# A change to a kernel

A Trainium2 kernel in Tile. Each change is traced through the code before it is run; then its result is given, and at the end why.

## The inputs

From the reference program:

~~~python
D_MODEL = 2048
BATCH = 1
SEQ = 256
DEPTH = 1
DEC_BATCH = 8
DEC_SEQ = 4
PAST_LEN = 2048
PAGE_SIZE = 128
D_CONV = D_MODEL // 2
CONV_A_WIDTH = 3
N_HEADS = 8
HEAD_DIM = 128
D_GDN = N_HEADS * HEAD_DIM
GDN_CONV_WIDTH = 4
CHUNK = 64
D_FF = 4 * D_MODEL
ALPHA = (2 * DEPTH) ** 0.25
BETA_INIT = (8 * DEPTH) ** -0.25
LN_EPS = 1e-5
NORM_EPS = 1e-6
SPLITS = (D_CONV, D_CONV, D_CONV, D_GDN, D_GDN, D_GDN, D_GDN, N_HEADS, N_HEADS, D_MODEL, D_MODEL)
D_PROJ = sum(SPLITS)
kernel_name = 'hybrid_shortconv_gdn_deepnorm_step'
_drawn_inputs = setup_inputs
def setup_inputs(seed: int = 0) -> dict:
    key = jax.random.key(seed)
    ks = jax.random.split(key, 24)
    f32 = jnp.float32
    nrm = lambda k, shape, s: jax.random.normal(k, shape, f32) * s
    col_scale = jnp.concatenate([
        jnp.ones((2 * D_CONV,), f32), jnp.full((D_CONV,), BETA_INIT, f32),
        jnp.ones((2 * D_GDN,), f32), jnp.full((D_GDN,), BETA_INIT, f32),
        jnp.ones((D_GDN + 2 * N_HEADS + 2 * D_MODEL,), f32)])
    dt = jnp.exp(jax.random.uniform(ks[5], (DEPTH, N_HEADS), f32, np.log(1e-3), np.log(1e-1)))
    return {
        'x_prompt': nrm(ks[0], (BATCH, SEQ, D_MODEL), 1.0),
        'x_sample': nrm(ks[1], (DEC_BATCH, DEC_SEQ, D_MODEL), 1.0),
        'state_conv_a': nrm(ks[2], (DEPTH, DEC_BATCH, CONV_A_WIDTH - 1, D_CONV), 1.0),
        'state_gdn_conv': nrm(ks[3], (DEPTH, DEC_BATCH, GDN_CONV_WIDTH - 1, 3 * D_GDN), 1.0),
        'state_gdn': nrm(ks[4], (DEPTH, DEC_BATCH, N_HEADS, HEAD_DIM, HEAD_DIM), 0.1),
        'w_in': nrm(ks[6], (DEPTH, D_MODEL, D_PROJ), D_MODEL ** -0.5) * col_scale,
        'conv_a_w': nrm(ks[7], (DEPTH, CONV_A_WIDTH, D_CONV), CONV_A_WIDTH ** -0.5),
        'gdn_conv_w': nrm(ks[8], (DEPTH, GDN_CONV_WIDTH, 3 * D_GDN), GDN_CONV_WIDTH ** -0.5),
        'a_log': jnp.log(jax.random.uniform(ks[9], (DEPTH, N_HEADS), f32, 1.0, 16.0)),
        'dt_bias': dt + jnp.log(-jnp.expm1(-dt)),
        'gdn_norm_w': 1.0 + nrm(ks[10], (DEPTH, HEAD_DIM), 0.02),
        'w_a_out': nrm(ks[11], (DEPTH, D_CONV, D_MODEL), BETA_INIT * D_CONV ** -0.5),
        'w_b_out': nrm(ks[12], (DEPTH, D_GDN, D_MODEL), BETA_INIT * D_GDN ** -0.5),
        'w_o': nrm(ks[13], (DEPTH, D_MODEL, D_MODEL), BETA_INIT * D_MODEL ** -0.5),
        'ln1_g': 1.0 + nrm(ks[14], (DEPTH, D_MODEL), 0.02),
        'ln1_b': nrm(ks[15], (DEPTH, D_MODEL), 0.02),
        'w_up': nrm(ks[16], (DEPTH, D_MODEL, D_FF), BETA_INIT * D_MODEL ** -0.5),
        'w_down': nrm(ks[17], (DEPTH, D_FF, D_MODEL), BETA_INIT * D_FF ** -0.5),
        'ln2_g': 1.0 + nrm(ks[18], (DEPTH, D_MODEL), 0.02),
        'ln2_b': nrm(ks[19], (DEPTH, D_MODEL), 0.02),
    }
def setup_inputs(seed=0):
    import zlib
    import numpy as np
    out = dict(_drawn_inputs(seed))
    spreads = {}
    factors = {'gdn_norm_w': 32.5, 'ln1_g': 7.372, 'ln1_b': 7.294, 'ln2_g': 8.091, 'ln2_b': 8.28}
    for name, (base, spread) in spreads.items():
        noise = np.random.default_rng([zlib.crc32(name.encode()), seed]).standard_normal(out[name].shape)
        drawn = base * np.exp(spread * noise) if base else spread * noise
        out[name] = __import__('jax').numpy.asarray(drawn.astype(out[name].dtype))
    for name, factor in factors.items():
        out[name] = (out[name] * factor).astype(out[name].dtype)
    return out
~~~

## The kernel

This version passes the check below. Parts that the changes do not touch are left out, as marked.

~~~python
from contextlib import ExitStack
import numpy as np
import concourse.bass as bass
import concourse.tile as tile
from concourse import mybir
from concourse._compat import with_exitstack
F32 = mybir.dt.float32
F32R = mybir.dt.float32r
I32 = mybir.dt.int32
AF = mybir.ActivationFunctionType
ALU = mybir.AluOpType
PSUM = bass.MemoryType.PSUM
P = 128
D = 2048
NP_ = 256
NS = 32
NT = NP_ + NS
NX = NT + 2
KT = D // P
H = 8
DFF = 8192
ALPHA = 2.0 ** 0.25
LN_EPS = 1e-5
NORM_EPS = 1e-6
INV_D = 1.0 / D
C_GB, C_GC, C_H, C_Q, C_K, C_V, C_Z, C_BA, C_MA, C_MB = (
    0, 1024, 2048, 3072, 4096, 5120, 6144, 7168, 7184, 9232)
GW = 256
KB = 4
AHEAD = 3
def _constants():
# ... lines 32 to 34 left out
    f["ident"] = k == m
    f["lcum"] = (k <= m) & (k // 64 == m // 64)
    f["lrem"] = (k > m) & (k // 64 == m // 64)
    f["ones"] = np.ones((P, P))
    f["hm"] = k // 64 == m // 64
# ... lines 40 to 48 left out
    inb = (ks >= 0) & (ks // 4 == mt // 4)
    f["lcums"] = inb & (ks <= mt)
    f["lrems"] = inb & (ks > mt)
    f["lsp"] = ks == mt
    same = k // 4 == m // 4
    f["l4"] = same & (k <= m)
    f["mbias4"] = np.where(same & (k <= m), 0.0, -1e30)
    f["mask1s"] = same & (k % 2 == 0) & (m == k + 1)
    f["sel"] = (k // 32) == (np.arange(8)[None, :] % 4)
    f["bm3"] = (ks >= 0) & (ks // 4 == np.arange(8)[None, :])
    f["bmask"] = (k % 32) // 4 == np.arange(8)[None, :]
    f["hmask"] = (k // 64) == np.arange(2)[None, :]
    offs, cols, o = {}, [], 0
    f["quart"] = (k % 32 == m % 32) * 0.25
    f["rowhi"] = np.isin(k, (0, 2, 3)) * 1.0
    f["rowlo"] = np.isin(k, (1, 4)) * 1.0
    early = ("lcum", "lrem", "lcums", "lrems", "lsp", "bm3", "hmask")
    late = ("quart", "rowhi", "rowlo")
    for n, a in [(n, a) for n, a in f.items() if n not in early + late] + [(n, f[n]) for n in early + late]:
        if n in (early[0], late[0]):
            offs["early" if n == early[0] else "late"] = o
        a = np.broadcast_to(np.asarray(a, np.float32), (P, a.shape[1]))
        offs[n] = (o, o + a.shape[1])
        o += a.shape[1]
        cols.append(a)
    fm = np.ascontiguousarray(np.concatenate(cols, 1), dtype=np.float32)
    g = {}
    j = k % 64
    for s in (8, 16, 32):
        g[s] = (j // (2 * s) == i // (2 * s)) & ((j // s) % 2 == 0) & ((i // s) % 2 == 1)
    g["s"] = same & ((k // 2) % 2 == 0) & ((m // 2) % 2 == 1)
    io, cols, o = {}, [], 0
    for n, a in g.items():
        io[n] = (o, o + a.shape[1])
        o += a.shape[1]
        cols.append(np.asarray(a, np.int32))
    im = np.ascontiguousarray(np.concatenate(cols, 1), dtype=np.int32)
    return fm, offs, im, io
CF, CF_AT, CI, CI_AT = _constants()
@with_exitstack
def hybrid_kernel(ctx: ExitStack, tc: tile.TileContext, A):
    nc = tc.nc
    ctx.enter_context(tc.manual_schedule())
    def pool(name, bufs=1, **kw):
        return ctx.enter_context(tc.tile_pool(name=name, bufs=bufs, **kw))
    cp = pool("cp")
    wp = pool("wp", 4)
    xp = pool("xp")
# ... lines 97 to 99 left out
    counter = [0]
    def nm(s):
        counter[0] += 1
        return f"{s}{counter[0]}"
    def gtile():
        n = nm("g")
        return gp.tile([P, 512], F32, tag="g", name=n)
    def bc(ap, n):
        sh = list(ap.shape)
        return ap.unsqueeze(len(sh)).to_broadcast(sh + [n])
    def bmid(ap, n):
        sh = list(ap.shape)
        return ap.unsqueeze(1).to_broadcast([sh[0], n] + sh[1:])
    act, dve, pe, gps, sp = nc.scalar, nc.vector, nc.tensor, nc.gpsimd, nc.sync
    def tt(out, a, b, op):
        dve.tensor_tensor(out=out, in0=a, in1=b, op=op)
    def stt(out, a, s, b, o0, o1):
        dve.scalar_tensor_tensor(out=out, in0=a, scalar=s, in1=b, op0=o0, op1=o1)
    MUL, ADD, SUB, MIN, MAX = ALU.mult, ALU.add, ALU.subtract, ALU.min, ALU.max
    w_in = A["w_in"][0]
    blocks = []
    def add_group(W, col0, row0, nk, acts, evac, width=NT):
        gi = dict(W=W, col0=col0, acts=acts, evac=evac, width=width)
        for j in range(nk // KB):
            blocks.append((gi, row0 + j * KB * P, j * KB, j == 0, j == nk // KB - 1))
    raw, his, los = {}, {}, {}
    due = {}
    fill = []
    def at(i, f):
        due.setdefault(i, []).append(f)
    def load(i):
        if i >= len(blocks):
            return
        gi, r0, k0, _, _ = blocks[i]
        t = wp.tile([P, KB, GW], F32, tag="raw", name=nm("raw"))
        sp.dma_start(t, gi["W"][r0:r0 + KB * P, gi["col0"]:gi["col0"] + GW]
                     .rearrange("(k p) c -> p k c", p=P))
        raw[i] = t
    def split_hi(i, step=KB):
        if i < len(blocks):
            his[i] = wp.tile([P, KB, GW], F32R, tag="hi", name=nm("hi"))
            for k in range(0, KB, step):
                act.copy(his[i][:, k:k + step], raw[i][:, k:k + step])
    def split_lo(i, step=KB):
        if i < len(blocks):
            los[i] = wp.tile([P, KB, GW], F32R, tag="lo", name=nm("lo"))
            r = raw.pop(i)
            for k in range(0, KB, step):
                tt(los[i][:, k:k + step], r[:, k:k + step], his[i][:, k:k + step], SUB)
    def matmuls(i):
        gi, r0, k0, first, last = blocks[i]
        if first:
            gi["ps"] = acp.tile([P, 2, 512], F32, tag="acc", name=nm("acc"))
# ... lines 153 to 156 left out
        for k in range(KB):
            for t in range(2):
# ... lines 159 to 163 left out
                en = last and k == KB - 1
                pe.matmul(o, wh, xh_, start=st, stop=False)
                pe.matmul(o, wh, xl_, start=False, stop=False)
                pe.matmul(o, wl, xh_, start=False, stop=en)
                if fill:
                    fill.pop(0)()
        if last:
            for n, f in enumerate(gi["evac"]):
                at(i + 1 + n, lambda f=f: f(ps))
    NE, NL = CF_AT["early"], CF_AT["late"]
    cf = cp.tile([P, NE], F32, name="cf")
    ci = cp.tile([P, CI.shape[1]], I32, name="ci")
    ao0 = ap_.tile([P, 2, H, NT], F32, tag="ao", name="ao0").rearrange("p a h t -> p (a h t)")
    cfe = ao0[:, 0:NL - NE]
    ph = {}
    def cst(n):
        a, b = CF_AT[n]
        if a >= NL:
            return ph["late"][:, a - NL:b - NL]
        return cf[:, a:b] if a < NE else cfe[:, a - NE:b - NE]
    def msk(n):
        a, b = CI_AT[n]
        return ci[:, a:b]
    ident = cst("ident")
    ones = cst("ones")
    xh = xp.tile([P, KT, NT], F32R, tag="XH", name="xh")
    xl = xp.tile([P, KT, NT], F32R, tag="XL", name="xl")
    hw = cp.tile([P, 24, 28], F32, name="hw")
    hwa = cp.tile([P, 8, 19], F32, name="hwa")
    lnp = cp.tile([P, 33], F32, name="lnp")
    wbar = ao0[:, 1024:1024 + 16 * KT].rearrange("p (k c) -> p k c", c=16)
    arow = cp.tile([P, 2, 8], F32, name="arow")
    epsc = cp.tile([P, 3], F32, name="epsc")
    stB = cp.tile([P, 24, 27], F32, name="stB")
    stA = cp.tile([P, 8, 18], F32, name="stA")
    gd = {}
    acts_x = lambda: (xh, xl)
    hooks = {}
    def conv_evac(sec, G, p):
        def piece(t):
            hh = 2 * p + t
            ti = sec * 8 + 4 * G + hh
            tl = {}
            def f(ps):
                gpool = gd["pool"]
                w1 = gpool.tile([P, 640], F32, tag="w1", name=nm("w1"), bufs=2)
                pad, cv = w1[:, 0:320], w1[:, 320:640]
                tl["cv"] = cv
                sm = pad[:, 259:315].rearrange("p (b s) -> p b s", s=7)
                gps.memset(pad[:, 0:3], 0.0)
                gps.tensor_copy(sm[:, :, 0:3], hw[:, ti, 0:24].rearrange("p (b j) -> p b j", j=3))
                act.copy(pad[:, 3:259], ps[:, t, 0:NP_])
                act.copy(sm[:, :, 3:7], ps[:, t, NP_:NT].rearrange("p (b s) -> p b s", s=4))
                c = cv[:, 0:312]
                dve.tensor_scalar(out=c, in0=pad[:, 0:312], scalar1=hw[:, ti, 24:25], scalar2=None, op0=MUL)
                for j in range(1, 4):
                    stt(c, pad[:, j:j + 312], hw[:, ti, 24 + j:25 + j], c, MUL, ADD)
                gps.tensor_copy(stB[:, ti, :].rearrange("p (g j) -> p g j", j=3),
                                pad[:, 256:319].rearrange("p (g s) -> p g s", s=7)[:, :, 0:3])
            def f2(ps):
                cv = tl["cv"]
                cs = cv[:, 259:315].rearrange("p (b s) -> p b s", s=7)[:, :, 0:4]
                if sec == 2:
                    act.activation(gd["v", G][:, hh // 2, :, hh % 2, :],
                                   cv[:, 0:NP_].rearrange("p (c x) -> p c x", c=4), AF.Silu)
                    act.activation(gd["vs", G][:, hh], cs, AF.Silu)
                else:
                    side_ = hh % 2 if sec == 1 else 1 - hh % 2
                    act.activation(gd["kq", G][:, hh, :, side_, :],
                                   cv[:, 0:NP_].rearrange("p (c x) -> p c x", c=4), AF.Silu)
                    act.activation(gd["kqs", G][:, 1 - sec, hh], cs, AF.Silu)
            return f, f2
        (a0, a1), (b0, b1) = piece(0), piece(1)
        def last(ps):
            a1(ps)
            b1(ps)
        return [a0, b0, last]
    mark = {}
    for G in range(2):
# ... lines 243 to 247 left out
    def h_evac(p):
        def f(ps):
            hs = gd["pool"].tile([P, 2, NT], F32, tag="hs", name=nm("hs"))
            act.copy(hs, ps[:, :, 0:NT])
            gd["hs"] = hs
        return [f]
    def gc_evac(p):
        def f(ps):
            pool_ = gd["pool"]
            pc, cc = (pool_.tile([P, 640], F32, tag="w1", name=nm("w1"), bufs=2).rearrange("p (t c) -> p t c", t=2)
                      for _ in range(2))
            gd["pc"], gd["cc"] = pc, cc
            hs = gd["hs"]
            gps.memset(pc[:, :, 0:2], 0.0)
            tt(pc[:, :, 2:258], ps[:, :, 0:NP_], hs[:, :, 0:NP_], MUL)
            for t in range(2):
                sm = pc[:, t, 258:306].rearrange("p (b s) -> p b s", s=6)
                gps.tensor_copy(sm[:, :, 0:2], hwa[:, 2 * p + t, 0:16].rearrange("p (b j) -> p b j", j=2))
                tt(sm[:, :, 2:6], ps[:, t, NP_:NT].rearrange("p (b s) -> p b s", s=4),
                   hs[:, t, NP_:NT].rearrange("p (b s) -> p b s", s=4), MUL)
        def f2(ps):
            pc, cc = gd["pc"], gd["cc"]
            for t in range(2):
                ti = 2 * p + t
                c = cc[:, t, 0:304]
                dve.tensor_scalar(out=c, in0=pc[:, t, 0:304], scalar1=hwa[:, ti, 16:17], scalar2=None, op0=MUL)
                for j in range(1, 3):
                    stt(c, pc[:, t, j:j + 304], hwa[:, ti, 16 + j:17 + j], c, MUL, ADD)
                gps.tensor_copy(stA[:, ti, :].rearrange("p (g j) -> p g j", j=2),
                                pc[:, t, 256:310].rearrange("p (g s) -> p g s", s=6)[:, :, 0:2])
        return [f, f2]
    def gb_evac(p):
        def f(ps):
            cc = gd["cc"]
            tt(gd["ao"][:, 0, 2 * p:2 * p + 2, 0:NP_], ps[:, :, 0:NP_], cc[:, :, 0:NP_], MUL)
            for t in range(2):
                tt(gd["ao"][:, 0, 2 * p + t, NP_:NT].rearrange("p (b s) -> p b s", s=4),
                   ps[:, t, NP_:NT].rearrange("p (b s) -> p b s", s=4),
                   cc[:, t, 258:306].rearrange("p (b s) -> p b s", s=6)[:, :, 0:4], MUL)
        return [f]
# ... lines 288 to 292 left out
    def z_evac(p):
        def f(ps):
            sz = gd["pool"].tile([P, 2, NT], F32, tag="hs", name=nm("sz"))
            act.activation(sz, ps[:, :, 0:NT], AF.Silu)
            o = gd["ao"][:, 1, 2 * p:2 * p + 2, :]
            stt(o, sz, lnp[:, 32:33], o, MUL, MUL)
        return [f]
# ... lines 300 to 303 left out
    def sig_evac(ps):
        sg = ph["pool"].tile([P, 2, NT], F32, tag="sg", name=nm("sg"), bufs=2)
        act.activation(sg, ps[:, :, 0:NT], AF.Sigmoid)
        ph["sg"] = sg
    def ya_evac(p):
        def f(ps):
            tt(ph["mg"][:, 2 * p:2 * p + 2, :], ps[:, :, 0:NT], ph["sg"], MUL)
        return [f]
    def yb_evac(p):
        def f(ps):
            if p == 0:
                ph["mh"] = ph["pool"].tile([P, KT, NT], F32R, tag="R1", name="mh")
                ph["ml"] = ph["pool"].tile([P, KT, NT], F32R, tag="R2", name="ml")
            s = slice(2 * p, 2 * p + 2)
            t = ph["pool"].tile([P, 2, NT], F32, tag="yt", name=nm("yt"), bufs=2)
            tt(t, ps[:, :, 0:NT], ph["sg"], MUL)
            tt(t, t, ph["mg"][:, s, :], ADD)
            act.copy(ph["mh"][:, s, :], t)
            tt(ph["ml"][:, s, :], t, ph["mh"][:, s, :], SUB)
        return [f]
# ... lines 324 to 329 left out
    def wo_evac(p):
        q = slice(2 * p, 2 * p + 2)
        def resid(ps):
            pl = ph["pool"]
            if p == 0:
                ph["dl"] = pl.tile([P, KT, NX], F32R, tag="R3", name="dl")
                ph["dh"] = pl.tile([P, KT, NX], F32R, tag="R4", name="dh")
                t = ap_.tile([P, 2, H, NT], F32, tag="ao", name="lns").rearrange("p a h t -> p (a h) t")
# ... lines 338 to 343 left out
            ph["s"] = pl.tile([P, 2, NT], F32, tag="yt", name=nm("s"), bufs=2)
# ... lines 345 to 349 left out
        def shift(ps):
            cps = gtile()
            dd = ph["s"]
            pe.matmul(cps[:, 0:NT], ones, dd[:, 0, :], start=True, stop=False)
            pe.matmul(cps[:, 0:NT], ones, dd[:, 1, :], start=False, stop=True)
            act.mul(ph["c"], cps[:, 0:NT], 1.0 / 256)
            tt(dd, dd, bmid(ph["c"], 2), SUB)
        def scaled(ps):
            dd, qa, da = ph["s"], ph["qa"], ph["da"]
            sd = ph["pool"].tile([P, 2, NT], F32, tag="sg", name=nm("sd"), bufs=2)
            for u in range(2):
                k = 2 * p + u
                dve.tensor_scalar(out=sd[:, u, :], in0=dd[:, u, :], scalar1=lnp[:, k:k + 1], scalar2=None, op0=MUL)
            act.copy(ph["dh"][:, q, 0:NT], sd)
            tt(ph["dl"][:, q, 0:NT], sd, ph["dh"][:, q, 0:NT], SUB)
        def sums(ps):
            dd, qa, da = ph["s"], ph["qa"], ph["da"]
            if p == 0:
                act.activation(qa, dd, AF.Square)
                act.copy(da, dd)
            else:
                s2 = ph["pool"].tile([P, 2, NT], F32, tag="sg", name=nm("sq"), bufs=2)
                act.activation(s2, dd, AF.Square)
                tt(da, da, dd, ADD)
                tt(qa, qa, s2, ADD)
        def both(*fs):
            def f(ps):
                for g in fs:
                    g(ps)
            return f
# ... lines 380 to 384 left out
    def norms(ps):
# ... lines 386 to 398 left out
        ph["acc"] = ph["pool"].tile([P, KT, NT], F32, tag="R1", name="acc")
    def residual1(p):
        tl = {}
        def f():
            _, _, av, nb = ph["ln"]
            q = slice(2 * p, 2 * p + 2)
            t = ph["pool"].tile([P, 2, NT], F32, tag="yt", name=nm("x1"), bufs=2)
            tt(t, ph["dh"][:, q, 0:NT], ph["dl"][:, q, 0:NT], ADD)
            tt(t, t, bmid(av, 2), MUL)
            for u in range(2):
                k = 2 * p + u
                stt(t[:, u, :], nb, lnp[:, k:k + 1], t[:, u, :], MUL, ADD)
            tl["t"] = t
        def f2():
            for u in range(2):
                k = 2 * p + u
                act.activation(ph["acc"][:, k, :], tl["t"][:, u, :], AF.Identity, bias=lnp[:, 16 + k:17 + k],
                               scale=ALPHA)
# ... lines 417 to 419 left out
    def up_evac(c, p):
        tl = {}
        def f(ps):
            pl = ph["pool"]
            _, _, av, nb = ph["ln"]
            if p == 0:
                ph["hh"] = xp.tile([P, KT, NT], F32R, tag="XH", name=nm("hh"))
                ph["hl"] = xp.tile([P, KT, NT], F32R, tag="XL", name=nm("hl"))
            s = slice(2 * p, 2 * p + 2)
            r = pl.tile([P, 2, NT], F32, tag="sg", name=nm("r"), bufs=2)
            q = pl.tile([P, 2, NT], F32, tag="yt", name=nm("r2"), bufs=2)
            w = pl.tile([P, 2, 2], F32, tag="w2", name=nm("w2"), bufs=2)
# ... lines 432 to 438 left out
        def f2(ps):
            s = slice(2 * p, 2 * p + 2)
            act.copy(ph["hh"][:, s, :], tl["q"])
            tt(ph["hl"][:, s, :], tl["q"], ph["hh"][:, s, :], SUB)
        return [f, f2]
    def down_evac(c, p):
        def f(ps):
            a = ph["acc"][:, 2 * p:2 * p + 2, :]
            tt(a, a, ps[:, :, 0:NT], ADD)
# ... lines 448 to 453 left out
            def rest(ps):
                for _ in hold:
                    for _ in _:
                        pass
                if p < 5:
                    tail_rows(p - 1)
            return [f, lambda ps: hold.extend(filter(None, [out_tiles(p, ps)])), rest]
        return [f]
    def tail_consts():
        g3 = ph["pool"].tile([P, KT, NT], F32, tag="R2", name="g3").rearrange("p k t -> p (k t)")
# ... lines 464 to 474 left out
    def tail_tiles():
        pl = ph["pool"]
        g4 = pl.tile([P, D + 256], F32R, tag="R4", name="g4")
        ph["m5"], ph["st5"] = g4[0:5, 0:D], g4[0:5, D:D + 256]
        r5 = pl.tile([P, KT * NX], F32, tag="R3", name="r5")
        ph["r5"] = r5[:, 0:2 * D].rearrange("p (a c) -> p a c", a=2)
        ph["Ys"], ph["cs"] = ph["r5"][:, 1, 0:512], ph["r5"][:, 1, 512:768]
        ph["bn"] = r5[:, 4096:4288].rearrange("p (b k s) -> p b k s", b=2, k=16)
        ph["bns"] = r5[:, 4288:4312].rearrange("p (k s) -> p k s", k=4)
        ph["sm"] = r5[:, 4320:4352]
        sp.dma_start(r5[0:3, 0:D], A["ln2_g"].to_broadcast([3, D]))
        sp.dma_start(r5[3:5, 0:D], A["ln2_b"].to_broadcast([2, D]))
    def tail_rows(n):
        c = slice(512 * n, 512 * n + 512)
        r5, m5 = ph["r5"], ph["m5"][:, c]
        raw_, lo = r5[0:5, 0, c], r5[0:5, 1, 1536:2048]
        act.copy(m5, raw_)
        tt(lo, raw_, m5, SUB)
        dve.tensor_scalar(out=m5, in0=m5, scalar1=cst("rowhi")[0:5, 0:1], scalar2=None, op0=MUL)
        stt(m5, lo, cst("rowlo")[0:5, 0:1], m5, MUL, ADD)
    def out_tiles(p, ps):
        if p == 0:
            ph["Y"] = ap_.tile([P, 2, D], F32, tag="ao", name="Y")
# ... lines 498 to 509 left out
        def scaled():
            for u in range(2):
                c = slice(256 * p + P * u, 256 * p + P * u + P)
                tt(Y[:, :, c], gv[u], bmid(ph["g2"][:, c], 2), MUL)
# ... lines 514 to 517 left out
        def sample():
            g2 = gtile()[:, 0:P]
            pe.transpose(g2, cs, ident)
            yield
            dve.bn_stats(out=ph["bns"][:, w, :], in_=g2)
            tt(Ys[:, w * P:(w + 1) * P], g2, ph["gs"][:, w * P:(w + 1) * P], MUL)
# ... lines 524 to 530 left out
    def final():
# ... lines 532 to 535 left out
        R = ph["pool"].tile([P, 2, 5], F32R, tag="mv", name="R")
# ... lines 537 to 555 left out
        def prepare(i):
            if i < 8:
                b, n = units[i]
                rank1[i] = gtile()
                pe.matmul(rank1[i], ph["st5"][:, b * P:(b + 1) * P], ph["m5"][:, 512 * n:512 * n + 512],
                          start=True, stop=True)
        prepare(1)
        rank1[0] = t0
        for i, (b, n) in enumerate(units):
# ... lines 565 to 572 left out
                if (b, n) == (0, 1):
                    pq = gtile()
                    pe.matmul(pq[:, 0:2], cst("quart"), mq, start=True, stop=True)
                    act.copy(me, pq[:, 0:2])
                if (b, n) == (0, 2):
                    stt(vs_, me[:, 0:1], me[:, 0:1], me[:, 1:2], MUL, SUB)
                    act.activation(ds, vs_, AF.Sqrt, bias=epsc[:, 0:1], scale=-1.0)
                if (b, n) == (0, 3):
                    dve.reciprocal(out=qs, in_=ds)
                    stt(ts, me[:, 0:1], -1.0, qs, MUL, MUL)
                    act.mul(ph["gs"], ph["gs"], ts)
                    gps.tensor_tensor(out=ph["gs"], in0=ph["gs"], in1=ph["bs"], op=ADD)
                if (b, n) == (1, 2):
                    stt(Ys, Ys, qs, ph["gs"], MUL, ADD)
# ... lines 587 to 597 left out
    tx_cm = tc.tile_pool(name="tx", bufs=1)
    tx = tx_cm.__enter__()
    warm = tx.tile([P, 512], mybir.dt.bfloat16, name="warm")
# ... lines 601 to 604 left out
    xr = [tx.tile([P, 3, 512], F32, name=f"xr{i}") for i in range(4)]
# ... lines 606 to 608 left out
    for i in range(4):
        c = slice(512 * i, 512 * i + 512)
        sp.dma_start(xr[i][:, 0:2, :], xpr[:, :, c])
        sp.dma_start(xr[i][0:NS, 2, :], xsr[:, c])
# ... lines 613 to 616 left out
    hwr = tx.tile([112, 768], F32, name="hwr")
    har = tx.tile([76, 256], F32, name="har")
    for g in range(4):
        c, c2 = slice(768 * g, 768 * g + 768), slice(256 * g, 256 * g + 256)
        gps.dma_start(hwr[28 * g:28 * g + 24, :], A["state_gdn_conv"][0].rearrange("b j c -> (b j) c")[:, c])
        gps.dma_start(hwr[28 * g + 24:28 * g + 28, :], A["gdn_conv_w"][0][:, c])
        gps.dma_start(har[19 * g:19 * g + 16, :], A["state_conv_a"][0].rearrange("b j c -> (b j) c")[:, c2])
        gps.dma_start(har[19 * g + 16:19 * g + 19, :], A["conv_a_w"][0][:, c2])
    lnr = tx.tile([33, P], F32, name="lnr")
    sp.dma_start(lnr[0:16, :], A["ln1_g"].rearrange("o (k p) -> (o k) p", p=P))
# ... lines 627 to 630 left out
    sp.dma_start(arow[:, 1, :], A["dt_bias"].to_broadcast([P, 8]))
    gps.memset(epsc[:, 0:1], LN_EPS)
    gps.memset(epsc[:, 1:2], NORM_EPS)
    gps.memset(epsc[:, 2:3], 1.28e-10)
    def x_tile(k):
        i, kk = k // 4, k % 4
        g = gtile()
        for b in range(2):
            pe.transpose(g[:, b * P:(b + 1) * P], xr[i][:, b, kk * P:(kk + 1) * P], ident)
        pe.transpose(g[:, NP_:NT], xr[i][0:NS, 2, kk * P:(kk + 1) * P], ident[0:NS, 0:NS])
        act.copy(xh[:, k, :], g[:, 0:NT])
        tt(xl[:, k, :], g[:, 0:NT], xh[:, k, :], SUB)
    def hist_tiles():
        g = gtile()
        for u in range(4):
            pe.transpose(g[:, u * 112:u * 112 + 112], hwr[:, u * P:(u + 1) * P], ident[0:112, 0:112])
        g2 = gtile()
        for u in range(2):
            pe.transpose(g2[:, u * 112:u * 112 + 112], hwr[:, (4 + u) * P:(5 + u) * P], ident[0:112, 0:112])
            pe.transpose(g2[:, 224 + u * 76:300 + u * 76], har[:, u * P:(u + 1) * P], ident[0:76, 0:76])
        pe.transpose(g2[:, 376:409], lnr, ident[0:33, 0:33])
        hv = hw.rearrange("p (g u) c -> p u g c", u=6)
        act.copy(hv[:, 0:4], g[:, 0:448].rearrange("p (u g c) -> p u g c", u=4, g=4))
        act.copy(hv[:, 4:6], g2[:, 0:224].rearrange("p (u g c) -> p u g c", u=2, g=4))
        act.copy(hwa.rearrange("p (g u) c -> p u g c", u=2),
                 g2[:, 224:376].rearrange("p (u g c) -> p u g c", u=2, g=4))
        act.copy(lnp, g2[:, 376:409])
    G_ = {}
    def gates():
        wba = gd["pool"].tile([P, KT, 32], F32R, tag="S0", name="wba")
        act.copy(wba[:, :, 0:16], wbar)
        tt(wba[:, :, 16:32], wbar, wba[:, :, 0:16], SUB)
        for _ in range(3):
            yield
        gb = gtile()
        for u, xx in enumerate((xh, xl)):
            for k in range(KT):
                pe.matmul(gb[0:32, 0:NT], wba[:, k, :], xx[:, k, :],
                          start=(k == 0 and u == 0), stop=(k == KT - 1 and u == 1))
            yield
        ba = gd["pool"].tile([P, 2, NT], F32, tag="hs", name="ba")[0:32, 0, :]
        act.copy(ba, gb[0:32, 0:NT])
        yield
        gt = gtile()
        for t, c in enumerate((0, 128, 160)):
            pe.transpose(gt[:, t * 32:t * 32 + 32], ba[:, c:c + P], ident[0:32, 0:32])
        bt = cp.tile([P, 3, 32], F32, name="bt")
        bs = cp.tile([P, 3, 16], F32, name="bs")
# ... lines 679 to 681 left out
        be = cp.tile([P, 3, 2, 8], F32, name="be")
        beta, g = be[:, :, 0, :], be[:, :, 1, :]
        act.activation(beta, bs[:, :, 0:8], AF.Sigmoid)
        u = cp.tile([P, 3, 8], F32, name="gu")
        e = cp.tile([P, 3, 8], F32, name="ge")
        w = cp.tile([P, 3, 8], F32, name="gw")
        ea = cp.tile([P, 8], F32, name="gea")
        tt(u, bs[:, :, 8:16], bmid(arow[:, 1, :], 3), ADD)
        stt(e, u, -1.0, u, MUL, MIN)
        act.activation(e, e, AF.Exp)
        act.activation(ea, arow[:, 0, :], AF.Exp)
        dve.tensor_scalar(out=w, in0=e, scalar1=1.0, scalar2=None, op0=ADD)
        stt(e, w, 1.0, e, SUB, SUB)
        act.activation(w, w, AF.Ln)
        tt(w, w, e, SUB)
        stt(w, u, 0.0, w, MAX, ADD)
        stt(g, w, -1.0, bmid(ea, 3), MUL, MUL)
        g2 = cp.tile([P, 2, 8, 2], F32, name="g2")
        tt(g2, bc(g[:, 0:2, :], 2), cst("hmask").unsqueeze(1).unsqueeze(1).to_broadcast([P, 2, 8, 2]), MUL)
        gm = cp.tile([P, 8, 8], F32, name="gm")
        tt(gm, bmid(g[:, 2, :], 8), bc(cst("bm3"), 8), MUL)
        yield
        yield
        q = gtile()
        gp_ = g[:, 0:2, :]
        pe.matmul(q[:, 0:16], cst("lcum"), gp_, start=True, stop=True)
        pe.matmul(q[:, 16:32], cst("lrem"), gp_, start=True, stop=True)
        pe.matmul(q[:, 32:64], ones, g2.rearrange("p a b c -> p (a b c)"), start=True, stop=True)
        pe.matmul(q[:, 64:128], ones, gm.rearrange("p a b -> p (a b)"), start=True, stop=True)
        pe.matmul(q[:, 128:136], cst("lcums"), g[:, 2, :], start=True, stop=True)
        pe.matmul(q[:, 136:144], cst("lrems"), g[:, 2, :], start=True, stop=True)
        pe.matmul(q[:, 144:160], cst("lsp"), be[:, 2, :, :], start=True, stop=True)
        ge = cp.tile([P, 96], F32, name="gexp")
        qt = cp.tile([P, 6, 2, 8], F32, name="qt")
# ... lines 716 to 720 left out
        gpt = cp.tile([P, 6, 4, 4], F32, name="gpt")
        gsw = cp.tile([P, 4, 4], F32, name="gsw")
# ... lines 723 to 725 left out
        for half in range(2):
            src = slice(64 * half, 64 * half + 64)
            for par in range(2):
                gps.tensor_copy(gv[64 * par:64 * par + 64, half], qv[src, par])
                gps.tensor_copy(gw[64 - 64 * par:128 - 64 * par, half], qv[src, par, 0])
        s4 = cp.tile([P, 4, 8], F32, name="s4")
        s1 = cp.tile([P, 4, 2], F32, name="s1")
        tt(s4, q[:, 128:160].rearrange("p (q h) -> p q h", h=8), bmid(cst("sel"), 4), MUL)
        dve.tensor_reduce(out=s1.rearrange("p a b -> p (a b)"), in_=s4.rearrange("p q (g h) -> p (q g) h", h=4),
                          axis=mybir.AxisListType.X, op=ADD)
        sx = cp.tile([P, 4, 2], F32, name="sx")
        act.activation(sx[:, 0:2, :], s1[:, 0:2, :], AF.Exp)
        dve.tensor_scalar(out=sx[:, 2, :], in0=sx[:, 0, :], scalar1=-1.0, scalar2=None, op0=MUL)
        dve.tensor_scalar(out=sx[:, 3, :], in0=s1[:, 0, :], scalar1=-1.0, scalar2=None, op0=MUL)
        G_.update(eg=gpt[:, 0], kd=gpt[:, 1], ngc=gpt[:, 2], neg=gpt[:, 3], beta=gpt[:, 4], g=gpt[:, 5], egs=gsw,
                  egl=ge[:, 0:32].rearrange("p (b h c) -> p b h c", b=2, c=2),
                  egls=ge[:, 32:96].rearrange("p (b h) -> p b h", b=8),
                  s_g=s1[:, 3, :], s_beta=s1[:, 2, :], s_eg=sx[:, 0, :], s_kd=sx[:, 1, :],
                  s_neg=sx[:, 2, :], s_ngc=sx[:, 3, :])
        yield
    def gdn(G):
        pl = gd["pool"]
        hs = slice(4 * G, 4 * G + 4)
        pr = slice(2 * G, 2 * G + 2)
        kq, kqs, vf, vfs = gd["kq", G], gd["kqs", G], gd["v", G], gd["vs", G]
        S0 = pl.tile([P, 4, 8, P], F32, tag="S0", name=nm("S0"))
        for hh in range(4):
            gps.dma_start(S0[:, hh], A["state_gdn"][0, :, 4 * G + hh].rearrange("b d e -> d b e"))
        def T(shape, tag):
            return pl.tile(shape, F32, tag=tag, name=nm(tag))
        def qc(ap):
            return ap.rearrange("p c r -> p (c r)")
# ... lines 758 to 766 left out
        gl = T([P, 4, 2, 64], "gl")
# ... lines 768 to 793 left out
        kds = T([P, P], "kds")
# ... lines 795 to 814 left out
        tt(sc[:, 0:1], G_["s_kd"][:, G:G + 1], srk, MUL)
        tt(sc[:, 1:2], G_["s_beta"][:, G:G + 1], srk, MUL)
        stt(sc[:, 2:3], sc[:, 1:2], -1.0, srk, MUL, MUL)
        E = T([P, 4, 2, 64], "E")
        tt(E, gr.rearrange("p (c r x) -> p c r x", c=4, r=2), bc(G_["ngc"][:, :, pr], 64), ADD)
        Ef = E.rearrange("p c r x -> p (c r) x")
        tt(Ef, Ef, bmid(cst("mbias"), 8), ADD)
        yield
        act.activation(Ef, Ef, AF.Exp)
        act.mul(kds, kds, sc[:, 0:1])
        kdf = kdec.rearrange("p c r x -> p (c r) x")
        tt(kdf, kdf, bc(qc(kdr), P), MUL)
        yield
        kkp, kqp = gtile(), gtile()
        for c in range(4):
            for hh in range(4):
# ... lines 831 to 834 left out
                pe.matmul(kqp[rows[par], q:q + 64], ks_, kq[:, hh, c, 1 - par, :], start=True, stop=True)
        nM = T([P, 8, 64], "gl")
        xt = T([P, 2, 8, 64], "xt")
        X, Tm = xt[:, 0], xt[:, 1]
        U = T([P, 8, 64], "U")
        tt(nM, Ef, bc(qc(nbr), 64), MUL)
        tt(nM, kkp.rearrange("p (q c) -> p q c", c=64), nM, MUL)
        tt(Ef, Ef, bc(rn[:, 0:8], 64), MUL)
        for par in range(2):
            tt(aT[rows[par], :, 64 - 64 * par:128 - 64 * par],
# ... lines 845 to 850 left out
        t8 = sqr[:, 128:192].rearrange("p (q j) -> p q j", q=8)
        i8 = cst("i8")
        tt(Tm, nM, bmid(cst("mask8"), 8), MUL)
        dve.tensor_reduce(out=n8, in_=Tm.rearrange("p q (b j) -> p q j b", b=8), axis=mybir.AxisListType.X, op=ADD)
        tt(n8, n8, bmid(cst("i8u"), 8), MUL)
        tt(n8, n8, bmid(i8, 8), ADD)
        tt(X.rearrange("p q (k j) -> p q k j", k=8), n8.unsqueeze(2).to_broadcast([P, 8, 8, 8]),
           i8.unsqueeze(1).unsqueeze(3).to_broadcast([P, 8, 8, 8]), MUL)
        kso = T([P, 2, P], "kso")
        pk = gtile()
        def states_of(hh):
            for u in range(2):
                gps.tensor_copy(kqm[:, 32 * u:32 * u + 544].rearrange("p (b x) -> p b x", x=68)[:, :, 0:4],
                                kqs[:, u, hh])
            o = pk[64 * (hh % 2):64 * (hh % 2) + 64, (hh // 2) * P:(hh // 2) * P + P]
            for b in range(8):
                pe.matmul(o, kqm[:, 64 * b:64 * b + 64], S0[:, hh, b, :], start=(b == 0), stop=(b == 7))
            for u in range(2):
                act.copy(kso[32 * hh:32 * hh + 32, u, :], o[32 * u:32 * u + 32, :])
        def pairs(out, a, b):
            for q in range(8):
                for par in range(2):
                    r = rows[par]
                    pe.matmul(out[r, q * 64:q * 64 + 64], a[r, q, :], b[r, q, :], start=True, stop=True)
# ... lines 875 to 877 left out
        n88 = gtile()
        pe.matmul(n88, cst("bo8"), X.rearrange("p q c -> p (q c)"), start=True, stop=True)
        nb = n88.rearrange("p (q k j) -> p q k j", q=8, k=8)
        dve.tensor_copy(u8, bmid(i8, 8))
        for j in range(1, 8):
            tt(t8[:, :, 0:j + 1], u8[:, :, 0:j + 1], nb[:, :, 0:j + 1, j], MUL)
            dve.tensor_reduce(out=u8[:, :, j], in_=t8[:, :, 0:j + 1], axis=mybir.AxisListType.X, op=ADD)
        tt(U.rearrange("p q (b j) -> p q b j", b=8), u8.unsqueeze(2).to_broadcast([P, 8, 8, 8]),
           cst("mask8").rearrange("p (b j) -> p b j", b=8).unsqueeze(1).to_broadcast([P, 8, 8, 8]), MUL)
        dve.transpose(out=Tf, in_=Uf)
        for _ in range(3):
            yield
        for s in (8, 16, 32):
            px = gtile()
            pairs(px, nM, Tm)
            act.copy(X, px.rearrange("p (q c) -> p q c", c=64))
            yield
            pq = gtile()
            pairs(pq, X, U)
            dve.copy_predicated(U, bmid(msk(s), 8), pq.rearrange("p (q c) -> p q c", c=64))
            if s < 32:
                dve.transpose(out=Tf, in_=Uf)
            states_of({8: 1, 16: 2, 32: 3}[s])
            yield
        for par in range(2):
            act.copy(U128[rows[par], :, 64 * par:64 * par + 64], U[rows[par]])
        osm = T([P, P], "osm")
        done = []
        def sample():
            sp1 = gtile()
            pe.matmul(sp1[:, 0:128], kst, kst, start=True, stop=True)
            pe.matmul(sp1[:, 128:256], kst, qst, start=True, stop=True)
            pe.matmul(sp1[:, 256:384], G_["s_g"][:, G:G + 1].to_broadcast([P, P]), cst("l4"), start=True, stop=True)
            pe.transpose(sp1[:, 384:512], vfs.rearrange("p h b t -> p (h b t)"), ident)
            nMs = T([P, P], "nMs")
            aTs = T([P, P], "aTs")
            Us = T([P, P], "Us")
            stt(Es, sp1[:, 256:384], G_["s_ngc"][:, G:G + 1], cst("mbias4"), ADD, ADD)
            act.activation(Es, Es, AF.Exp)
            vs = T([P, P], "vs")
            act.mul(vs, sp1[:, 384:512], snk)
            stt(nMs, sp1[:, 0:128], sc[:, 2:3], Es, MUL, MUL)
            stt(aTs, sp1[:, 128:256], srk, Es, MUL, MUL)
            tt(Us, nMs, cst("mask1s"), MUL)
            tt(Us, Us, ident, ADD)
            dve.transpose(out=Ts, in_=Us)
            yield
            yield
            pxs = gtile()
            pe.matmul(pxs[:, 0:P], nMs, Ts, start=True, stop=True)
            act.copy(Xs, pxs[:, 0:P])
            stt(vs, kso[:, 0, :], G_["s_neg"][:, G:G + 1], vs, MUL, ADD)
            act.mul(osm, kso[:, 1, :], G_["s_eg"][:, G:G + 1])
            yield
            pqs = gtile()
            pe.matmul(pqs[:, 0:P], Xs, Us, start=True, stop=True)
            dve.copy_predicated(Us, msk("s"), pqs[:, 0:P])
            yield
            pv_ = gtile()
            pe.matmul(pv_[:, 0:P], Us, vs, start=True, stop=True)
            vns = T([P, P], "vns")
            act.mul(vns, pv_[:, 0:P], sc[:, 1:2])
            yield
            po = gtile()
            pe.matmul(po[:, 0:P], aTs, vns, start=True, stop=True)
            tt(osm, osm, po[:, 0:P], ADD)
            done.append(1)
            kdx = pl.tile([P, 2, P], F32R, tag="kdx", name=nm("kdx"))
            vnx = pl.tile([P, 2, P], F32R, tag="kso", name=nm("vnx"))
            for w, src in ((kdx, kds), (vnx, vns)):
                act.copy(w[:, 0, :], src)
                tt(w[:, 1, :], src, w[:, 0, :], SUB)
            vm = []
            for u, tag in enumerate(("vmh", "vml")):
                vm.append(pl.tile([P, 8, P], F32R, tag=tag, name=nm(tag)))
                yield
                gps.tensor_tensor(out=vm[u], in0=bmid(vnx[:, u, :], 8), in1=bc(cst("bmask"), P), op=MUL)
            yield
            for hh in range(4):
                for j in range(2):
                    pn = gtile()
                    r = slice(32 * hh, 32 * hh + 32)
                    w = slice(4 * j, 4 * j + 4)
                    pe.matmul(pn, kdx[r, 0, :], vm[0][r, w, :], start=True, stop=False)
                    pe.matmul(pn, kdx[r, 0, :], vm[1][r, w, :], start=False, stop=False)
                    pe.matmul(pn, kdx[r, 1, :], vm[0][r, w, :], start=False, stop=True)
                    for b in range(4):
                        bb = 4 * j + b
                        stt(S0[:, hh, bb, :], S0[:, hh, bb, :], G_["egls"][:, bb, 4 * G + hh:4 * G + hh + 1],
                            pn[:, b * P:(b + 1) * P], MUL, ADD)
                    yield
                gps.dma_start(A["new_gdn_sample"][0, :, 4 * G + hh].rearrange("b d e -> d b e"), S0[:, hh])
        while cur[0] < mark["kqv_end", G] + 3:
            yield
        aux.append(sample())
        v = T([P, 4, 2, P], "v")
        for u in range(2):
            vt = gtile()
            for w in range(4):
                pe.transpose(vt[:, w * P:(w + 1) * P], vf[:, w % 2, 2 * u + w // 2].rearrange("p a x -> p (a x)"), ident)
            tt(v[:, 2 * u:2 * u + 2].rearrange("p c r x -> p (c r) x"), vt.rearrange("p (q x) -> p q x", q=4),
               bc(nr[:, 4 * u:4 * u + 4], P), MUL)
        yield
        S = T([P, 4, P], "E")
        o = T([P, 4, 2, P], "xt")
        for c in range(4):
            blk, half = c // 2, c % 2
            if c:
# ... lines 986 to 989 left out
                for hh in range(4):
                    r = rows[hh % 2]
                    stt(v[r, c, hh // 2, :], p1[r, hh, :], G_["neg"][r, c, 2 * G + hh // 2:2 * G + hh // 2 + 1],
                        v[r, c, hh // 2, :], MUL, ADD)
                for par in range(2):
                    r = rows[1 - par]
                    tt(o[r, c], p1[r, par::2, :], bc(G_["egs"][r, c, pr], P), MUL)
                yield
            p2 = gtile()
            for p in range(2):
                pe.matmul(p2[:, p * P:(p + 1) * P], U128[:, 2 * c + p, :], v[:, c, p, :], start=True, stop=True)
            tt(v[:, c], p2[:, 0:256].rearrange("p (r x) -> p r x", r=2), bc(brk[:, c, :], P), MUL)
            yield
            p3, p4 = [gtile()[:, 0:256].rearrange("p (h c) -> p h c", h=2) for _ in range(2)], gtile()
# ... lines 1004 to 1014 left out
            else:
                for hh in range(4):
                    stt(S[:, hh, :], S[:, hh, :], G_["egl"][:, blk, 4 * G + hh, half:half + 1],
                        p3[hh % 2][:, hh // 2, :], MUL, ADD)
                tt(o[:, c], o[:, c], p4v, ADD)
            yield
        gps.dma_start(A["new_gdn_prompt"][0, 0, hs].rearrange("h d e -> d h e"), S)
        while not done:
            yield
        so = T([P, 9], "so")
        of = o.rearrange("p c r x -> p (c r) x")
# ... lines 1026 to 1032 left out
        stt(so, so, 1.0 / P, sq9, MUL, ADD)
        act.activation(so, so, AF.Sqrt, bias=epsc[:, 2:3])
        dve.reciprocal(out=so, in_=so)
        tt(of, of, bc(so[:, 0:8], P), MUL)
        act.mul(osm, osm, so[:, 8:9])
        yield
        yield
        for u in range(2):
            pt = gtile()
            for w in range(4):
                pe.transpose(pt[:, w * P:(w + 1) * P], of[:, 4 * u + w, :], ident)
            pv = pt.rearrange("p (c r s x) -> p s c r x", c=2, r=2, s=2)
            for par in range(2):
                act.copy(gd["ao"][:, 1, 4 * G + par:4 * G + 4:2, P * u:P * u + P].rearrange("p r (c x) -> p c r x", c=2),
                         pv[:, 1 - par])
        pt = gtile()
        pe.transpose(pt[:, 0:P], osm, ident)
        act.copy(gd["ao"][:, 1, hs, NP_:NT], pt[:, 0:P].rearrange("p (h t) -> p h t", h=4))
        yield
    def states():
        while cur[0] < mark["z"]:
            yield
        tags = ["gl", "vmh", "vml"]
        for src, n, npr, ntl, prompt, sample in (
                (stB, 27, 3, 24, A["new_gdn_conv_prompt"][0, 0], A["new_gdn_conv_sample"][0]),
                (stA, 18, 2, 8, A["new_conv_a_prompt"][0, 0], A["new_conv_a_sample"][0])):
            for q0 in range(0, ntl // 4, 4):
                nq = min(4, ntl // 4 - q0)
                pt = gtile()
                st = gd["pool"].tile([P, 512], F32, tag=tags.pop(), name=nm("st"))
                for q in range(nq):
                    t = 4 * (q0 + q)
                    pe.transpose(pt[0:4 * n, q * P:(q + 1) * P], src[:, t:t + 4, :].rearrange("p t r -> p (t r)"),
                                 ident)
                act.copy(st[0:4 * n, 0:nq * P], pt[0:4 * n, 0:nq * P])
                for u in range(4):
                    so = st[n * u:n * u + n, 0:nq * P].rearrange("r (q c) -> r q c", c=P)
                    for dst, r in ((prompt, slice(0, npr)), (sample.rearrange("b j c -> (b j) c"), slice(npr, n))):
                        d = dst.rearrange("r (q u c) -> r q u c", u=4, c=P)
                        gps.dma_start(d[:, q0:q0 + nq, u, :], so[r])
                yield
    def side():
        yield from gates()
        for G in range(2):
            while cur[0] < mark["kqv", G] + 20 or aux:
                yield
            yield from gdn(G)
        aux.append(states())
    cur = [0]
    aux = []
    his[0] = wp.tile([P, KB, GW], F32R, tag="hi", name=nm("hi"))
    los[0] = wp.tile([P, KB, GW], F32R, tag="lo", name=nm("lo"))
    t = raw.pop(0)
    for k in range(KB + 2):
        if k < KB:
            x_tile(k)
        if k > 1:
            act.copy(his[0][:, k - 2], t[:, k - 2])
            tt(los[0][:, k - 2], t[:, k - 2], his[0][:, k - 2], SUB)
    load(4)
    for i in range(3):
# ... lines 1094 to 1104 left out
    for p in range(8):
        for n, f in enumerate(residual1(p)):
            at(mark["up"] + 6 + 4 * p + n, f)
    for i in range(3, len(blocks)):
        cur[0] = i
        split_hi(i + AHEAD)
        if i == 4:
            hist_tiles()
            tx_cm.__exit__(None, None, None)
            gcm = tc.tile_pool(name="gdn", bufs=1)
            gpool = gcm.__enter__()
            gd["pool"] = gpool
            for G in range(2):
                gd["kq", G] = gpool.tile([P, 4, 4, 2, 64], F32, tag="kq", name=f"kq{G}", bufs=2)
                gd["kqs", G] = gpool.tile([P, 2, 4, 8, 4], F32, tag="kqs", name=f"kqs{G}", bufs=2)
                gd["v", G] = gpool.tile([P, 2, 4, 2, 64], F32, tag="vf", name=f"vf{G}")
                gd["vs", G] = gpool.tile([P, 4, 8, 4], F32, tag="vfs", name=f"vfs{G}")
        if i > 3 and sgen:
# ... lines 1123 to 1130 left out
            if i == mark["conv"] + 1:
                gd["ao"] = ap_.tile([P, 2, H, NT], F32, tag="ao", name="ao")
# ... lines 1133 to 1135 left out
        if i == mark["merge"]:
# ... lines 1137 to 1139 left out
            r1 = p3.tile([P, KT, NT], F32R, tag="R1", name="ahl")
            r4 = p3.tile([P, KT, NX], F32R, tag="R4", name="ohl")
            ph["mg"] = p3.tile([P, KT, NX], F32, tag="R3", name="mg")[:, :, 0:NT]
            def halves(key, r, src):
                for q in range(2):
                    s = slice(4 * q, 4 * q + 4)
                    s8 = slice(8 + 4 * q, 12 + 4 * q)
                    act.copy(r[:, s, 0:NT], src[:, s, :])
                    tt(r[:, s8, 0:NT], src[:, s, :], r[:, s, 0:NT], SUB)
                ph[key + "h"], ph[key + "l"] = r[:, 0:8, :], r[:, 8:16, :]
# ... lines 1150 to 1161 left out
_INS = ['x_prompt', 'x_sample', 'state_conv_a', 'state_gdn_conv', 'state_gdn', 'w_in', 'conv_a_w', 'gdn_conv_w',
        'a_log', 'dt_bias', 'gdn_norm_w', 'w_a_out', 'w_b_out', 'w_o', 'ln1_g', 'ln1_b', 'w_up', 'w_down',
        'ln2_g', 'ln2_b']
_OUTS = [('y_prompt', (1, 256, 2048)), ('y_sample', (8, 4, 2048)), ('new_conv_a_prompt', (1, 1, 2, 1024)),
# ... lines 1166 to 1168 left out
def kernel(**inputs):
# ... lines 1170 to 1175 left out
    for name, a in given.items():
        arrays[f"in_{name}_dram"] = a
        aps[name] = nc.dram_tensor(f"in_{name}_dram", a.shape, mybir.dt.from_np(a.dtype), kind="ExternalInput").ap()
    for i, (name, shape) in enumerate(_OUTS):
        aps[name] = nc.dram_tensor(f"out_{i}_dram", shape, F32, kind="ExternalOutput").ap()
# ... lines 1181 to 1185 left out
~~~

## The check

Each version is built for the chip and then run in the instruction-level simulator with its race detector on. The run must end, and the outputs must be finite and agree with the reference within bounds. A version can fail by a data race, a semaphore race, a deadlock, NaN or inf, wrong values, a read of memory that it has not written, or a refusal by the build. The simulator fills memory that was never written with NaN and refuses most reads of bytes that still belong to an earlier tile. Tile gives a tile its slot at its first write; tiles of one tag take their slots in the order in which the code first writes them, while other ready work may be reordered; a deadlock over slots is found when the kernel is built.

## Change 1, to the kernel above

~~~diff
--- before.py
+++ after.py
@@ -62,7 +62,8 @@
     f["quart"] = (k % 32 == m % 32) * 0.25
     f["rowhi"] = np.isin(k, (0, 2, 3)) * 1.0
     f["rowlo"] = np.isin(k, (1, 4)) * 1.0
-    early = ("lcum", "lrem", "lcums", "lrems", "lsp", "bm3", "hmask")
+    f["same32"] = k % 32 == m % 32
+    early = ("same32", "lcum", "lrem", "lcums", "lrems", "lsp", "bm3", "hmask")
     late = ("quart", "rowhi", "rowlo")
     for n, a in [(n, a) for n, a in f.items() if n not in early + late] + [(n, f[n]) for n in early + late]:
         if n in (early[0], late[0]):
@@ -194,6 +195,7 @@
     wbar = ao0[:, 1024:1024 + 16 * KT].rearrange("p (k c) -> p k c", c=16)
     arow = cp.tile([P, 2, 8], F32, name="arow")
     epsc = cp.tile([P, 3], F32, name="epsc")
+    same32 = cp.tile([P, P], F32R, name="same32")
     stB = cp.tile([P, 24, 27], F32, name="stB")
     stA = cp.tile([P, 8, 18], F32, name="stA")
     gd = {}
@@ -658,6 +660,7 @@
     G_ = {}
     def gates():
         wba = gd["pool"].tile([P, KT, 32], F32R, tag="S0", name="wba")
+        act.copy(same32, cst("same32"))
         act.copy(wba[:, :, 0:16], wbar)
         tt(wba[:, :, 16:32], wbar, wba[:, :, 0:16], SUB)
         for _ in range(3):
@@ -942,25 +945,42 @@
             pe.matmul(po[:, 0:P], aTs, vns, start=True, stop=True)
             tt(osm, osm, po[:, 0:P], ADD)
             done.append(1)
-            kdx = pl.tile([P, 2, P], F32R, tag="kdx", name=nm("kdx"))
-            vnx = pl.tile([P, 2, P], F32R, tag="kso", name=nm("vnx"))
-            for w, src in ((kdx, kds), (vnx, vns)):
-                act.copy(w[:, 0, :], src)
-                tt(w[:, 1, :], src, w[:, 0, :], SUB)
-            vm = []
-            for u, tag in enumerate(("vmh", "vml")):
-                vm.append(pl.tile([P, 8, P], F32R, tag=tag, name=nm(tag)))
+            xs = pl.tile([P, 2, 2, P], F32R, tag="gl", name=nm("xs"))
+            for w, src in enumerate((kds, vns)):
+                act.copy(xs[:, 0, w, :], src)
+                tt(xs[:, 1, w, :], src, xs[:, 0, w, :], SUB)
+            yield
+            yield
+            banks = []
+            for pair in range(2):
+                pb = gtile()
+                for u in range(2):
+                    r = slice(32 * (2 * pair + u), 32 * (2 * pair + u) + 32)
+                    for part in range(2):
+                        pe.matmul(pb[:, 256 * u:256 * u + 256], same32[r, :],
+                                  xs[r, part].rearrange("p w d -> p (w d)"), start=(part == 0), stop=(part == 1))
+                banks.append(pb.rearrange("p (u w d) -> p u w d", u=2, w=2))
+            kv3 = []
+            for pair in range(2):
+                kv = pl.tile([P, 2, 2, P], F32R, tag=("U", "gl")[pair], name=nm("kv3"))
+                kv3.append(kv)
+                act.copy(kv, banks[pair])
+                for w, a_, b_ in ((0, 64, 128), (1, 32, 64), (1, 96, 128)):
+                    tt(kv[a_:b_, :, w, :], banks[pair][a_:b_, :, w, :], kv[a_:b_, :, w, :], SUB)
                 yield
-                gps.tensor_tensor(out=vm[u], in0=bmid(vnx[:, u, :], 8), in1=bc(cst("bmask"), P), op=MUL)
+            vm = {}
+            def spread(hh):
+                if hh < 4:
+                    vm[hh] = pl.tile([P, 8, P], F32R, tag=("vmh", "vml")[hh % 2], name=nm("vm"))
+                    gps.tensor_tensor(out=vm[hh], in0=bmid(kv3[hh // 2][:, hh % 2, 1, :], 8), in1=bc(cst("bmask"), P),
+                                      op=MUL)
+            spread(0)
             yield
             for hh in range(4):
+                spread(hh + 1)
                 for j in range(2):
                     pn = gtile()
-                    r = slice(32 * hh, 32 * hh + 32)
-                    w = slice(4 * j, 4 * j + 4)
-                    pe.matmul(pn, kdx[r, 0, :], vm[0][r, w, :], start=True, stop=False)
-                    pe.matmul(pn, kdx[r, 0, :], vm[1][r, w, :], start=False, stop=False)
-                    pe.matmul(pn, kdx[r, 1, :], vm[0][r, w, :], start=False, stop=True)
+                    pe.matmul(pn, kv3[hh // 2][:, hh % 2, 0, :], vm[hh][:, 4 * j:4 * j + 4, :], start=True, stop=True)
                     for b in range(4):
                         bb = 4 * j + b
                         stt(S0[:, hh, bb, :], S0[:, hh, bb, :], G_["egls"][:, bb, 4 * G + hh:4 * G + hh + 1],
~~~

### Trace

1. The diff, hunk by hunk.
- Hunk 1: adds the 128-column constant `same32` (k % 32 == m % 32) and makes it `early[0]`; `cfe` grows by 128 columns.
- Hunk 2: new `cp` tile `same32`, [P, P] F32R, 512 bytes per partition.
- Hunk 3: `act.copy(same32, cst("same32"))` at the head of `gates`.
- Hunk 4: removes `kdx`, `vnx` and the two `vm` tiles. Adds `xs` (tag "gl"), two `gtile` banks with eight matmuls, `kv3` (tags "U", "gl"), `spread` (tags "vmh", "vml"), and one 128-row matmul per (hh, j) in place of three 32-row ones.

2. Does the larger `cfe` run into `wbar`? `cfe = ao0[:, 0:NL - NE]` and `wbar = ao0[:, 1024:...]`. The early widths: lcum 128, lrem 128, bm3 8, hmask 2, and lcums, lrems, lsp at most 128 each (`ks`, `mt` are left out; their matmul outputs span 128 partitions). The sum is 650 before and 778 after, below 1024. NE is unchanged, because `offs["early"]` is set at `early[0]` and the same non-early constants precede it. The load of `cfe` is in left-out lines.

3. Who writes `same32` before its first read? The copy in `gates` runs before `gdn(0)`, since `side` does `yield from gates()` first. It reads `cfe` inside `ao0`, ahead of the `lcum` reads in the same function, so it falls within the life of `ao0`. ScalarE, SBUF to SBUF, is legal. Values 0 and 1 survive the F32R rounding exactly.

4. Tag "gl" for `xs`. Size: 2·2·128·4 = 2048 bytes, equal to `gl` [P, 4, 2, 64] and `nM` [P, 8, 64]. The `gdn` pool has bufs=1. `nM` is last read by `pairs(px, nM, Tm)` for s = 32, which precedes `aux.append(sample())`. `xs` is written in full: [:, 0, w] by the copy and [:, 1, w] by the subtraction, for w = 0, 1. The slot is free by then.

5. The second "gl" tile, `kv3[1]`. Its first write, `act.copy(kv, banks[1])`, needs `xs` released. The last readers of `xs` are the eight matmuls, all issued in the `banks` loop before that copy, and none of them waits on ScalarE work that comes later. `kv3[0]` takes "U" (2048 bytes), whose last read is the `U128` copy before `sample` starts. `states()` takes "gl", "vmh" and "vml" only after `gdn(1)` returns and `mark["z"]` is reached. `gdn(1)` waits on `or aux`, so its `gl` and `U` follow the end of sample 0. For G = 1, `states` is appended to `aux` while sample 1 may still be running; whether it overlaps depends on the driver lines 1123 to 1130, which are left out.

6. The new matmuls, by hand.
- pair 0, u 0: r = 0:32, output `pb[:, 0:256]`, part 0 with start, part 1 with stop.
- pair 0, u 1: r = 32:64, output `pb[:, 256:512]`, the same `pb`.
- pair 1, u 0: r = 64:96, a new `pb`, columns 0:256.
- pair 1, u 1: r = 96:128, columns 256:512 of that `pb`.
`pb` is [P, 512] fp32, 2048 bytes, exactly one bank. Both operands start at the same partition (0, 32, 64, 96), and K = 32. The output covers all 128 partitions.

7. Do the written-bits survive two groups in one bank? Group u 0 finishes both parts before the start of u 1. That start clears bits, not data, and nothing accumulates into columns 0:256 afterwards. The sums are kept.

8. Can the writes of u 0 and u 1 overlap in the bank? The Trainium skill, "TensorE: Matmul & The Clock Gate", states that the row tile comes from the operands' start partition and that matmuls on distinct row groups run concurrently, starting about 4 ns apart. The pair 0, u 0, part 1 matmul is row tile 0. The next TensorE instruction, u 1, part 0, is row tile 32. Both write all four quadrants of `pb`. Program order fixes start and end order there, but not exclusion. The Trainium skill, "PSUM — Partial Sum Buffer", states that different row tiles may not access one bank at the same time, that software must synchronise them, and that two such writes into one bank and quadrant raise the collision error, here at 256 columns each.

9. Does any line separate them? No `yield` lies inside the `for pair` loop, so no other matmul is placed between. The inputs of u 1 (`same32`, `xs`) are the ones u 0 already waited for, so u 1 brings no new wait on another engine. Tile gives two TensorE instructions queue order only, which is not enough across row tiles; the safe form is a PSUM tile per row tile. The removed code had that form: `pn = gtile()` per (hh, j), with all three matmuls on one `r`. The new loop puts rows 0:32 and 32:64 in one tile, and rows 64:96 and 96:128 in another. This is an unordered bank conflict, present on every schedule, first in pair 0 of G = 0.

10. Values, had the bank been safe. out[m, (w d)] = xs[32·h + m % 32, hi] + lo, so head h = 2·pair + u is replicated on four quadrants. After the copy and subtractions: w = 0 holds hi, hi, lo, lo; w = 1 holds hi, lo, hi, lo. Contraction over 128 partitions gives hi·hi + hi·lo + lo·hi + lo·lo, the full product. `bmask` is (k % 32) // 4 == b, valid on every quadrant. Head hh maps to `kv3[hh // 2][:, hh % 2]`, for hh = 3 pair 1, u 1, rows 96:128. The arithmetic matches the old three-term sum and adds the fourth term.

11. The subtractions read one PSUM and one SBUF input at starts 64 (64 partitions), 32 and 96 (32 each), with all operands on the same partitions. Each follows the ScalarE copy through its read of `kv`, so the two engines are apart on the bank. `banks[1]` is held across one `yield`; the depth of `gp` is left out.

12. The `vm` rotation: vm[0] "vmh", vm[1] "vml", vm[2] "vmh" written at hh = 1 after the hh = 0 matmuls that free it, vm[3] "vml" at hh = 2; `spread(4)` does nothing. The GpSimd queue holds the store of `S0[:, 0]` ahead of `spread(2)`, and that store depends only on hh = 0 work. No cycle forms. GpSimd touches SBUF only. Space: +512 bytes for `same32`, −1024 for the dropped "kdx".

13. Weighing. Layout, slots and arithmetic close on the printed lines. The one fault found is that of steps 8 and 9: two row tiles write one PSUM bank back to back with queue order only. It is certain on every schedule. A refusal at build or a slot deadlock through the unseen `gp` depth remains possible but is not shown. The forecast is a PSUM bank conflict reported as a data race.

Verdict before the run: it fails with a data race (chance of passing: 17 in 100).

### Result

The version failed with a data race.

~~~text
PsumBankConflict: PSUM bank conflict (core 0): PE WRITE(g274_2488) and the earlier PE WRITE(g274_2488) both use PSUM bank 6, partitions 0-31, and nothing orders them: the earlier instruction is PE instruction #1443 and engine PE is only synchronized with PE instructions through #1415. PSUM collision: two Tensor Engine matmuls from different row tiles (stationary operands at SBUF partitions 0 and 32, tiling mode 32x128) write the same PSUM bank quadrant (partitions 0-127 and 0-127) without ordering. The PE array runs different row tiles of one tiling mode concurrently; on trn2 this is NRT error 1004 (PSUM_COLLISION) at 4 or more fp32 columns per matmul and silently wrong sums at 1-2 columns.
Prior Instruction I-2490 :  PE Matmult out=[dt.float32@g274_2488_set:[[512, 128], [1, 256]]] in=[dt.float32r@xs262_2387_set+256:[[512, 32], [1, 256]], dt.float32r@same32_85_set:[[128, 32], [1, 128]]] start_tensor_calc=False stop_tensor_calc=True tile_size=(32, 128) tile_position=(0, 0) 
Current Instruction I-2491 :  PE Matmult out=[dt.float32@g274_2488_set+256:[[512, 128], [1, 256]]] in=[dt.float32r@xs262_2387_set+16384:[[512, 32], [1, 256]], dt.float32r@same32_85_set+4096:[[128, 32], [1, 128]]] start_tensor_calc=True stop_tensor_calc=False tile_size=(32, 128) tile_position=(32, 0) 
~~~

## Trying a fix

Steps 8 and 9 found it: PE WRITE I-2490 (tile_position (0, 0), closing columns 0:256) and I-2491 (tile_position (32, 0), opening columns 256:512) are pair 0's two heads in one `pb`, g274_2488, bank 6. Each head needs its own PSUM tile; pair 1 has the same slip.

~~~diff
--- before.py
+++ after.py
@@ -952,20 +952,20 @@
             yield
             yield
-            banks = []
+            kv3 = []
             for pair in range(2):
-                pb = gtile()
+                banks = []
                 for u in range(2):
+                    pb = gtile()
                     r = slice(32 * (2 * pair + u), 32 * (2 * pair + u) + 32)
                     for part in range(2):
-                        pe.matmul(pb[:, 256 * u:256 * u + 256], same32[r, :],
+                        pe.matmul(pb[:, 0:256], same32[r, :],
                                   xs[r, part].rearrange("p w d -> p (w d)"), start=(part == 0), stop=(part == 1))
-                banks.append(pb.rearrange("p (u w d) -> p u w d", u=2, w=2))
-            kv3 = []
-            for pair in range(2):
+                    banks.append(pb[:, 0:256].rearrange("p (w d) -> p w d", w=2))
                 kv = pl.tile([P, 2, 2, P], F32R, tag=("U", "gl")[pair], name=nm("kv3"))
                 kv3.append(kv)
-                act.copy(kv, banks[pair])
-                for w, a_, b_ in ((0, 64, 128), (1, 32, 64), (1, 96, 128)):
-                    tt(kv[a_:b_, :, w, :], banks[pair][a_:b_, :, w, :], kv[a_:b_, :, w, :], SUB)
+                for u in range(2):
+                    act.copy(kv[:, u], banks[u])
+                    for w, a_, b_ in ((0, 64, 128), (1, 32, 64), (1, 96, 128)):
+                        tt(kv[a_:b_, u, w, :], banks[u][a_:b_, w, :], kv[a_:b_, u, w, :], SUB)
                 yield
             vm = {}
~~~

Each PSUM tile now takes one row tile, and a reused slot waits for its readers. Four `gtile` calls replace two, but at most two serve one pair and none stays unread across a `yield`; other code takes three together. All `xs` reads still precede the first write of `kv3[1]`, so tag "gl" closes no cycle. SBUF is unchanged. Remaining risks are slot order in the left-out driver and a later fault hidden by this one. Chance of passing: 85 in 100.

The patched version passed the check.

The run confirms the separate tiles: no bank conflict or slot deadlock is reported, and the outputs agree (not run on a chip). The patch cures the fault and keeps the `same32` spreading and the 128-row matmuls. It gives up the packing of two heads into one bank, and pair 1's matmuls now come after pair 0's `yield`, not ahead of the first copy. No run tested that move alone.

## Why change 1 failed

The rule comes from the Trainium skill, "PSUM — Partial Sum Buffer": different row tiles may not access one bank at once, and software must order them. Disjoint columns do not help. By that page a chip is harmed too: error 1004 at 4 or more columns, and these matmuls write 256 (not run on a chip). Before the change, each `pn = gtile()` took matmuls on a single `r`, and a reused slot waited for its readers.

The trace in hindsight. Steps 8 and 9 decided it and hold. The message does not name G; G = 0 is likely. Step 2 took upper bounds for left-out widths; steps 5 and 11 left the driver lines and the depth of `gp` open. The first run already showed that the build neither refused the kernel nor found a slot deadlock, which settles that doubt of step 13. It did not test the values of steps 10 to 12. The patched version keeps the ranges of step 11's subtractions, the `spread` order and the tags, and its run passed, so the check found no second fault in what it keeps. The two-head copies and subtractions of change 1 were never run on a sound bank.

To carry over. When a change packs several matmul outputs into one PSUM tile, compare the start partitions of their operands. Matmuls of one tiling mode from different row tiles that write the same quadrants of one bank need different banks, most simply a PSUM tile each, or an explicit order, even at disjoint columns.
